# A change to a kernel

A Trainium2 kernel in raw Bass. Each change is traced through the code before it is run; then its result is given, and at the end why.

## The inputs

From the reference program:

~~~python
D_MODEL = 1024
BATCH = 1
SEQ = 512
DEPTH = 1
DEC_BATCH = 8
DEC_SEQ = 16
PAST_LEN = 256
CHUNK = 64
N_META = 16
META_CHUNK = -1
Q_BLOCK = 128
D_CONV = D_MODEL
CONV_W = 3
N_HEADS = 8
D_QK = 64
D_V = 2 * D_QK
D_ATTN = N_HEADS * D_V
PROJ_SIZES = (D_CONV, D_CONV, D_CONV, N_HEADS * 2 * D_QK, N_HEADS * 2 * D_QK, D_ATTN, D_MODEL, D_MODEL)
PROJ_SPLITS = (D_CONV, 2 * D_CONV, 3 * D_CONV, 3 * D_CONV + N_HEADS * 2 * D_QK, 3 * D_CONV + N_HEADS * 4 * D_QK, 3 * D_CONV + N_HEADS * 4 * D_QK + D_ATTN, 3 * D_CONV + N_HEADS * 4 * D_QK + D_ATTN + D_MODEL)
D_PROJ = 3 * D_CONV + N_HEADS * 4 * D_QK + D_ATTN + 2 * D_MODEL
N_GROUPS = 4
EXP_PER_GROUP = 8
N_EXPERTS = N_GROUPS * EXP_PER_GROUP
TOP_K_INNER = 2
D_EXPERT = D_MODEL // 4
ALPHA = (2.0 * DEPTH) ** 0.25
BETA = (8.0 * DEPTH) ** -0.25
LN_EPS = 1e-5
RMS_EPS = 1e-5
kernel_name = 'hybrid_conv_diffattn_hmoe_stream_step'
_drawn_inputs = setup_inputs
def setup_inputs(seed: int = 0) -> dict:
    key = jax.random.key(seed)
    ks = jax.random.split(key, 24)
    nrm = jax.random.normal
    f32 = jnp.float32
    return {
        'x_prompt': nrm(ks[0], (BATCH, SEQ, D_MODEL), f32),
        'x_sample': nrm(ks[1], (DEC_BATCH, DEC_SEQ, D_MODEL), f32),
        'cache_k': nrm(ks[2], (DEPTH, DEC_BATCH, N_META + PAST_LEN, N_HEADS, 2 * D_QK), f32),
        'cache_v': nrm(ks[3], (DEPTH, DEC_BATCH, N_META + PAST_LEN, N_HEADS, D_V), f32),
        'state_conv': nrm(ks[4], (DEPTH, DEC_BATCH, CONV_W - 1, D_CONV), f32),
        'meta_tokens': nrm(ks[5], (N_META, D_MODEL), f32),
        'w_in': nrm(ks[6], (DEPTH, D_MODEL, D_PROJ), f32) * D_MODEL ** -0.5,
        'conv_w': nrm(ks[7], (DEPTH, CONV_W, D_CONV), f32) * CONV_W ** -0.5,
        'lambda_qk': nrm(ks[8], (DEPTH, 4, D_QK), f32) * 0.1,
        'subln_g': 1.0 + 0.02 * nrm(ks[9], (DEPTH, D_V), f32),
        'w_branch': nrm(ks[10], (DEPTH, 2, D_CONV, D_MODEL), f32) * D_CONV ** -0.5,
        'w_out': nrm(ks[11], (DEPTH, D_MODEL, D_MODEL), f32) * (D_MODEL ** -0.5 * BETA),
        'ln1_g': 1.0 + 0.02 * nrm(ks[12], (DEPTH, D_MODEL), f32),
        'ln1_b': 0.02 * nrm(ks[13], (DEPTH, D_MODEL), f32),
        'w_group': nrm(ks[14], (DEPTH, D_MODEL, N_GROUPS), f32) * D_MODEL ** -0.5,
        'b_group': 0.01 * nrm(ks[15], (DEPTH, N_GROUPS), f32),
        'w_router': nrm(ks[16], (DEPTH, D_MODEL, N_EXPERTS), f32) * D_MODEL ** -0.5,
        'b_router': 0.01 * nrm(ks[17], (DEPTH, N_EXPERTS), f32),
        'w_gate_up': nrm(ks[18], (DEPTH, N_EXPERTS, D_MODEL, 2 * D_EXPERT), f32) * D_MODEL ** -0.5,
        'w_down': nrm(ks[19], (DEPTH, N_EXPERTS, D_EXPERT, D_MODEL), f32) * (D_EXPERT ** -0.5 * BETA),
        'ln2_g': 1.0 + 0.02 * nrm(ks[20], (DEPTH, D_MODEL), f32),
        'ln2_b': 0.02 * nrm(ks[21], (DEPTH, D_MODEL), f32),
    }
def setup_inputs(seed=0):
    import zlib
    import numpy as np
    out = dict(_drawn_inputs(seed))
    spreads = {}
    factors = {'subln_g': 6.148, 'b_group': 174.034, 'b_router': 8.0, 'ln2_g': 25.573, 'ln2_b': 23.831}
    for name, (base, spread) in spreads.items():
        noise = np.random.default_rng([zlib.crc32(name.encode()), seed]).standard_normal(out[name].shape)
        drawn = base * np.exp(spread * noise) if base else spread * noise
        out[name] = jnp.asarray(drawn.astype(out[name].dtype))
    for name, factor in factors.items():
        out[name] = (out[name] * factor).astype(out[name].dtype)
    return out
~~~

## The kernel

This version passes the check below. Parts that the changes do not touch are left out, as marked.

~~~python
from contextlib import ExitStack
import concourse.bass as bass
import numpy as np
from concourse import mybir
F32 = mybir.dt.float32
F32R = mybir.dt.float32r
U32 = mybir.dt.uint32
I32 = mybir.dt.int32
ALU = mybir.AluOpType
ACT = mybir.ActivationFunctionType
AX = mybir.AxisListType
P = 128
D = 1024
KT = D // P
META, SEQ, STREAMS, NEW, PAST = 16, 512, 8, 16, 256
SAMPLE = STREAMS * NEW
T = META + SEQ + SAMPLE
TOK = SEQ + SAMPLE
HALF = T // 2
TB = TOK // P
# ... lines 21 to 25 left out
LAM_INIT = 0.2
ALPHA = 2.0 ** 0.25
EPS = 1e-5
# ... lines 29 to 34 stand in the diff
ROUND = 1.5 * 2 ** 23
NONE = 1 << 15
COL = {"h": 0, "bg": D, "cg": 2 * D, "q": 3 * D, "k": 4 * D, "v": 5 * D, "gc": 6 * D, "ga": 7 * D}
UNITS = ["h", "cg", "bg", "gc", "ga", "k", "v", "q"]
NU = len(UNITS)
C_ID, C_SPREAD, C_MASK, C_UPPER = 0, 128, 384, 640
C_GROUP, C_EXPERT, C_BLOCK, C_FIRST, C_SIGN, C_TOKEN, C_COLUMN = 768, 800, 832, 848, 880, 881, 892
C_END = C_COLUMN + P
def constants():
# ... lines 44 to 46 left out
    for g in range(2):
        for r in range(P):
            s, q = 4 * g + r // 32, r % 16
            c[r, C_SPREAD + P * g + 16 * s + q] = 1.0
            c[r, C_MASK + P * g:C_MASK + P * (g + 1)] = np.where(row // 16 == s, 0.0, MASKED)
# ... lines 52 to 61 left out
def wait(eng, sem, value):
    if not isinstance(value, int) or value > 0:
        eng.wait_ge(sem, value)
def slab(nc, ctx, name, floats):
    base = (nc.sbuf_base + 31) // 32 * 32
    ctx.enter_context(nc.sbuf_tensor(name, [P, floats], F32))
    return lambda name, shape, dt, at: nc.alloc_sbuf_tensor_at(name, shape, dt, offset=base + 4 * at)
def project_and_attend(nc, d, keep):
    with ExitStack() as ctx:
        sb = lambda name, shape, dt=F32: ctx.enter_context(nc.sbuf_tensor(name, shape, dt))
        pb = lambda name, shape: ctx.enter_context(nc.psum_tensor(name, shape, F32))
        sem = lambda name: ctx.enter_context(nc.semaphore(name))
        yc, ya, const = keep["yc"], keep["ya"], keep["const"]
        x_hi, x_lo = keep["x_hi"], keep["x_lo"]
        w_raw = sb("w_raw", [P, 2, KT, P])
        w_hi, w_lo = sb("w_hi", [P, 2, KT, P], F32R), sb("w_lo", [P, 2, KT, P], F32R)
# ... lines 78 to 101 left out
        x_rows = [buf[:, 8 * n:8 * n + 8, :].rearrange("p a b -> p (a b)") for buf in (k_cache, v_cache) for n in range(2)]
# ... lines 103 to 107 left out
        square, root, ones, eps, gain = sb("square", [P, TOK]), sb("root", [P, TOK]), sb("ones", [P, P]), sb("eps", [P, 1]), sb("gain", [P, 2])
# ... lines 109 to 114 left out
        ident = const[:, C_ID:C_ID + P]
# ... lines 116 to 121 left out
        s = {n: sem("a_" + n) for n in names}
        x_in = [sem(f"a_x_in{b}") for b in range(TB)]
        w_in_sem = [sem("a_w_in0"), sem("a_w_in1")]
        gate_stored = [sem("a_gate_stored0"), sem("a_gate_stored1")]
        gate_in = [sem("a_gate_in0"), sem("a_gate_in1")]
        evicted = [sem("a_evicted0"), sem("a_evicted1")]
# ... lines 128 to 217 left out
        def _(pe):
# ... lines 219 to 303 left out
            def turn_cache(i, f):
                if f % 2 == 0:
                    bank, full, free, n = bank_t, "t_full", "t_free", fill_t(i, f // 2)
                else:
                    bank, full, free, n = bank_o, "o_full", "o_free", fill_o(i, f // 2) + 1
# ... lines 309 to 437 left out
        def _(act):
# ... lines 439 to 510 left out
            def take_turned(i, b):
                act.wait_ge(s["t_full"], fill_t(i, T_PROMPT + b) + 1)
                act.copy(mixT[:, 0:b + 1, P * b:P * (b + 1)], bank_t[:, 0:P * (b + 1)].rearrange("p (t q) -> p t q", q=P))
                cols = slice(P * b, P * (b + 1))
                act.copy(mixT_meta[0:32, cols], meta_T[b]).then_inc(s["t_free"], 1)
# ... lines 516 to 519 left out
            def take_rows(i, n):
                if n == 0:
                    wait(act, s["kv_stored"], 96 * i)
                rows = (k_rows, v_rows)[n]
# ... lines 524 to 633 left out
        def _(v):
# ... lines 635 to 637 left out
                v.tensor_tensor(w_lo[:, u % 2], w_raw[:, u % 2], w_hi[:, u % 2].bitcast(F32), ALU.subtract).then_inc(s["split_lo"], 1)
# ... lines 639 to 674 left out
            def evict_cg(i):
# ... lines 676 to 687 left out
                for t in (2, 1, 0):
                    tap = taps[:, bass.ds(i, 1), t:t + 1].rearrange("p a b -> p (a b)")
                    to = conv[:, SEQ:TOK].rearrange("p (s q) -> p s q", q=NEW)
# ... lines 691 to 749 left out
            def take_turned(i, b):
                v.wait_ge(s["t_free"], fill_t(i, T_PROMPT + b) + 1)
                cols = slice(P * b, P * (b + 1))
                v.tensor_tensor(mixT_meta[32:64, cols], meta_T[b], mixT_meta[0:32, cols].bitcast(F32),
                                ALU.subtract).then_inc(s["mix_meta_lo"], 1)
                v.tensor_copy(mixT_meta[64:96, cols], mixT_meta[0:32, cols].bitcast(F32)).then_inc(s["mix_meta_copied"], 1)
# ... lines 756 to 765 left out
            def norm(i):
# ... lines 767 to 770 left out
                v.scalar_tensor_tensor(y, y, gain[:, 1:2], root[:], ALU.mult, ALU.mult).then_inc(s["normed"], 1)
            def split_conv():
                for k in range(KT):
                    v.wait_ge(s["yc_hi_done"], k + 1)
                    v.tensor_tensor(x_lo[:, k, 0:TOK], yc[:, k], x_hi[:, k, 0:TOK].bitcast(F32), ALU.subtract).then_inc(s["yc_lo_done"], 1)
            def split_head(k):
                v.wait_ge(s["ya_hi_done"], k + 1)
                v.tensor_tensor(ya_lo[:, k], ya[:, k], ya_hi[:, k].bitcast(F32), ALU.subtract).then_inc(s["ya_lo_done"], 1)
            def evict_branch(br, m, par):
                n = BRANCH[br] + m
                v.wait_ge(s["gate_ready"], KT * br + m + 1)
                for half in range(2):
                    cols = slice(TOK // 2 * half, TOK // 2 * (half + 1))
                    v.wait_ge(s["half_done"], 2 * n + half + 1)
                    to = one(yc, m, cols) if br == 0 else gated[:, cols]
                    v.tensor_tensor(to, bank_u[half][:, 0:TOK // 2], gate[:, par, cols], ALU.mult).then_inc(evicted[half], 1)
            def norm_and_evict(i):
# ... lines 788 to 797 left out
                v.scalar_tensor_tensor(y, y, gain[:, 1:2], root[:], ALU.mult, ALU.mult).then_inc(s["normed"], 1)
# ... lines 799 to 853 left out
            def second_branch(q, par, end):
# ... lines 855 to 859 left out
                if end:
                    v.wait_ge(s["gate_ready"], 2 * KT)
                    for half in range(2):
# ... lines 863 to 866 left out
                        v.tensor_tensor(one(yc, m, cols), gated[:, cols], one(yc, m, cols), ALU.add).then_inc(s["merged_done"], 1)
                        v.wait_ge(s["merged_hi"], m + half + 1)
                        v.tensor_tensor(one(x_lo, m, cols), one(yc, m, cols), one(x_hi, m, cols).bitcast(F32), ALU.subtract)
# ... lines 870 to 872 left out
                v.tensor_tensor(one(yc, m), gated, one(yc, m), ALU.add).then_inc(s["merged_done"], 1)
                v.wait_ge(s["merged_hi"], m + 1)
                v.tensor_tensor(one(x_lo, m), one(yc, m), one(x_hi, m).bitcast(F32), ALU.subtract)
            turns(v, body, second_branch)
def route(nc, d, keep):
    with ExitStack() as ctx:
        sb = lambda name, shape, dt=F32: ctx.enter_context(nc.sbuf_tensor(name, shape, dt))
        sem = lambda name: keep["sem"]("r_" + name)
        m_hi, m_lo, const, h = keep["x_hi"], keep["x_lo"], keep["const"], keep["h"]
        eid, hot, over, expd, weights, soft = keep["eid"], keep["hot"], keep["over"], keep["expd"], keep["weights"], keep["soft"]
        ident = const[:, C_ID:C_ID + P]
        up, down = keep["up_raw"][0], keep["down_raw"][0]
        w_raw = [keep["w_out_raw"][:, k, :] for k in range(2)]
        w_raw += keep["w_out_late"] + [up[:, 2 * k:2 * k + 2, :].rearrange("p a n -> p (a n)") for k in range(3)]
# ... lines 887 to 898 stand in the diff
        ones = sb("ones1", [P, P])
        above_count, spare_f = sb("above_count", [1, EXPERTS, TB - 1]), sb("spare_f", [1, 1])
        column, choice_id = keep["column"], sb("choice_id", [P, 2 * TB])
        work, rank = sb("work", [P, 2, 2, EXPERTS]), sb("rank", [P, 2, TB])
        place, of_block = sb("place", [P, TB, 2, P]), sb("of_block", [P, TB, 2, 2 * EXPERTS])
        empty = sb("empty", [P, 2 * EXPERTS])
        choice, token = keep["choice"], keep["token"]
        ps = keep["ps"]
# ... lines 907 to 922 stand in the diff
            for k in range(2, 4):
                sp.dma_start(x_rows[:, k - 2], d["x_prompt"][0, P * (k - 2):P * (k - 1), :]).then_inc(x_loaded[k - 2], 16)
# ... lines 925 to 934 stand in the diff
            sp.wait_ge(split_lo, KT)
# ... lines 936 to 942 stand in the diff
                sp.dma_start(d["h_rows"][P * b:P * (b + 1), :], h[:, b, :]).then_inc(h_stored[b % 2], 16)
            sp.wait_ge(h_ready, 2 * TB)
            sp.dma_start(d["h_rows"][P * (TB - 1):TOK, :], h[:, TB - 1, :]).then_inc(h_stored[(TB - 1) % 2], 16)
            load_expert(1)
            sp.dma_start(keep["ln2_g"], d["ln2_g"].to_broadcast((P, D))).then_inc(keep["ln2_in"], 16)
# ... lines 948 to 958 stand in the diff
                        pe.matmul(out, m_hi[:, k, rows], w_hi[:, k, cols], start=(k == 0), stop=False)
                        pe.matmul(out, m_lo[:, k, rows], w_hi[:, k, cols], start=False, stop=False)
# ... lines 961 to 985 stand in the diff
                          start=(b == 0), stop=True, skip_group_check=True)
                out = bank_c[:, EXPERTS * (b + 1):EXPERTS * (TB + 1)].rearrange("p (t e) -> p t e", e=EXPERTS)
                pe.matmul(out, ones[:], both[:, b:b + 1, :].to_broadcast((P, TB - b, EXPERTS)),
                          start=False, stop=True, skip_group_check=True).then_inc(prefixed, 1)
            def table(b):
                pe.wait_ge(placed, 2 * (b + 1))
                if b < TB - 1:
                    pe.wait_ge(blocks_placed, b + 1)
                for n in range(2):
                    last = pe.matmul(bank_table[:, 0:2 * EXPERTS], place[:, b, n, :], of_block[:, b, n, :],
                                     start=(b == 0 and n == 0), stop=(b == TB - 1 and n == 1))
                if b == TB - 1:
                    last.then_inc(table_done, 1)
# ... lines 999 to 1027 stand in the diff
                act.wait_ge(w_loaded[k], 16)
                act.copy(w_hi[:, k], w_raw[k]).then_inc(split_hi, 1)
# ... lines 1030 to 1048 stand in the diff
            for x in range(2):
                act.copy(down_hi[:, 0, x, :], down_raw[:, x, :]).then_inc(keep["down_hi_done"], 1)
            act.wait_ge(shifted_ready, TB)
            act.activation(expd[:], shifted[:], ACT.Exp).then_inc(exp_done, 1)
            act.wait_ge(weights_ready, 1)
            act.activation(keep["diag_alpha"], ident, ACT.Copy, scale=ALPHA)
            for b in range(TB):
# ... lines 1056 to 1062 stand in the diff
                for n in range(2):
                    for x, which in enumerate((TB * n + b, b)):
# ... lines 1065 to 1075 stand in the diff
            for j in range(2):
                g.indirect_dma_start(out=keep["rows"][:, j, :], out_offset=None, in_=d["h_rows"],
                                     in_offset=bass.IndirectOffsetOnAxis(ap=token[:, j:j + 1], axis=0),
                                     bounds_check=TOK - 1, oob_is_err=False).then_inc(rows_in[j], 16)
        def vector(v):
            for k in range(KT):
# ... lines 1082 to 1129 stand in the diff
                v.max_index(idx8[:], top8[:], masked[:])
                v.tensor_tensor(shifted[:, b, 4:5], top8[:, 1:2], top8[:, 0:1], ALU.subtract).then_inc(shifted_ready, 1)
                v.drain()
                v.tensor_copy(picks[:, b, :], idx8[:, 0:2]).then_inc(picked, 1)
                v.drain()
                for n in range(2):
                    v.tensor_scalar(hot[:, n, b, :], const[:, C_EXPERT:C_EXPERT + EXPERTS], picks[:, b, n:n + 1], None, ALU.is_equal)
                v.drain()
                v.tensor_tensor(both[:, b, :], hot[:, 0, b, :], hot[:, 1, b, :], ALU.add).then_inc(both_ready, 1)
            def select(b0, b1):
                n = b1 - b0
                v.wait_ge(prefixed, b1)
                ahead = bank_c[:, EXPERTS * b0:EXPERTS * b1].rearrange("p (a b e) -> p a b e", a=1, e=EXPERTS).to_broadcast((P, 2, n, EXPERTS))
                v.tensor_tensor(work[:, :, 0:n, :], hot[:, :, b0:b1, :], ahead, ALU.mult)
                v.drain()
                v.tensor_reduce(rank[:, :, b0:b1], work[:, :, 0:n, :], AX.X, ALU.add)
                v.drain()
# ... lines 1147 to 1165 stand in the diff
            v.drain()
            v.tensor_tensor(soft[:, 2, :], soft[:, 0, :], soft[:, 1, :], ALU.mult)
            v.drain()
            v.reciprocal(weights[:, 0, :], soft[:, 2, :])
# ... lines 1170 to 1174 left out
            v.scalar_tensor_tensor(token[:, 0:EXPERTS], bank_table[:, EXPERTS:2 * EXPERTS], -1.0, empty[:, EXPERTS:2 * EXPERTS], ALU.add, ALU.add).then_inc(token_ready, 1)
            v.scalar_tensor_tensor(choice[:, 0:EXPERTS], bank_table[:, 0:EXPERTS], -1.0, empty[:, 0:EXPERTS], ALU.add, ALU.add)
            v.tensor_copy(over[:], bank_c[:, 0:EXPERTS * (TB + 1)].rearrange("p (b e) -> p b e", e=EXPERTS))
            v.drain()
            v.tensor_tensor(above_count[:], over[0:1, TB:TB + 1, :].rearrange("p a e -> p e a").to_broadcast((1, EXPERTS, TB - 1)),
                            const[0:1, C_FIRST + 1:C_FIRST + TB].rearrange("p (a x) -> p a x", a=1).to_broadcast((1, EXPERTS, TB - 1)), ALU.is_gt)
            v.drain()
            v.tensor_reduce(spare_f[:], above_count[:], AX.XY, ALU.add)
# ... lines 1183 to 1185 left out
            for x in range(3):
                t = slice(2 * x, 2 * x + 2)
                v.wait_ge(keep["up_hi_done"], x + 1)
                v.tensor_tensor(up_lo[:, t, :], keep["up_raw"][0][:, t, :], up_hi[:, t, :].bitcast(F32), ALU.subtract).then_inc(keep["up_lo_done"], 1)
        return {"sync": sync, "tensor": tensor, "scalar": scalar, "gpsimd": gpsimd, "vector": vector}
def run_experts(nc, d, keep):
    with ExitStack() as ctx:
        sb = lambda name, shape, dt=F32: ctx.enter_context(nc.sbuf_tensor(name, shape, dt))
        sem = lambda name: keep["sem"]("e_" + name)
        const, eid = keep["const"], keep["eid"]
        ident = const[:, C_ID:C_ID + P]
        up_raw, down_raw, (up_hi, up_lo), (down_hi, down_lo) = keep["up_raw"], keep["down_raw"], keep["up_parts"], keep["down_parts"]
        rows, y_rows = keep["rows"], keep["y_rows"]
# ... lines 1199 to 1205 left out
        two = lambda n: [sem(n + "0"), sem(n + "1")]
        rows_in, y_stored = keep["rows_in"], two("y_stored")
        up_in, down_in, up_hi_done, up_lo_done, down_hi_done, down_lo_done = (
            keep[n] for n in ("up_in", "down_in", "up_hi_done", "up_lo_done", "down_hi_done", "down_lo_done"))
        (up_used, down_used, x_turned, x_hi_done, x_lo_done,
         silu_done, act_done, a_turned, a_hi_done, a_lo_done, y_taken) = (sem(n) for n in (
             "up_used", "down_used", "x_turned",
             "x_hi_done", "x_lo_done", "silu_done", "act_done", "a_turned", "a_hi_done", "a_lo_done", "y_taken"))
        spare_laid, spare_table, spare_ready = (sem(n) for n in ("spare_laid", "spare_table", "spare_ready"))
# ... lines 1215 to 1226 left out
        free = y_rows[:].rearrange("p a n -> p (a n)")
        cut = lambda at, n: free[:, at:at + n]
        place = cut(0, 2 * TB * P).rearrange("p (n b c) -> p n b c", n=2, c=P)
# ... lines 1230 to 1245 left out
        def sync(sp):
            def body(j, n, par, first, left):
# ... lines 1248 to 1257 left out
                wait(sp, up_lo_done, 4 * j - 4)
                sp.dma_start(up_raw[par][:].rearrange("p (a b) n -> p a (b n)", b=2), up).then_inc(up_in[par], 16)
                wait(sp, down_lo_done, 2 * j - 2)
# ... lines 1261 to 1267 left out
        def gpsimd(g):
            def gather(j):
                wait(g, x_turned, 2 * (j - 1))
# ... lines 1271 to 1290 left out
        def tensor(pe):
            def turn_rows(j, n, par):
                pe.wait_ge(rows_in[par], 16 * (n + 1))
                for half in range(2):
                    wait(pe, x_lo_done, 2 * j - 1 + half)
                    for k in range(4):
                        kk = 4 * half + k
# ... lines 1298 to 1366 left out
        def scalar(act):
            def split_up(j, n, par, parts=range(4)):
                act.wait_ge(up_in[par], 16 * (n + 1))
                for x in parts:
                    wait(act, up_used, 4 * j - 3 + x)
                    act.copy(up_hi[:, 2 * x:2 * x + 2, :], up_raw[par][:, 2 * x:2 * x + 2, :]).then_inc(up_hi_done, 1)
# ... lines 1373 to 1414 left out
        def vector(v):
            def split_up(j, par, parts=range(4)):
                for x in parts:
                    v.wait_ge(up_hi_done, 4 * j + x + 1)
                    s = slice(2 * x, 2 * x + 2)
                    v.tensor_tensor(up_lo[:, s, :], up_raw[par][:, s, :], up_hi[:, s, :].bitcast(F32), ALU.subtract).then_inc(up_lo_done, 1)
# ... lines 1421 to 1506 left out
def combine(nc, d, keep):
    with ExitStack() as ctx:
        sb = lambda name, shape, dt=F32: ctx.enter_context(nc.sbuf_tensor(name, shape, dt))
        sem = lambda name: keep["sem"]("c_" + name)
        h = keep["h"]
        ln_g, ln_b, small_in = keep["ln2_g"], keep["ln2_b"], keep["ln2_in"]
        diag, diag_alpha = keep["diag"], keep["diag_alpha"]
        stats, mv, scratch, eps = keep["stats2"], keep["mv2"], keep["scratch2"], keep["eps2"]
# ... lines 1515 to 1517 left out
        summed, var_ready, root_done, taken, scaled, rescaled, y_ready, last_ready, y_stored = (sem(n) for n in (
            "summed", "var_ready", "root_done", "taken", "scaled", "rescaled", "y_ready", "last_ready", "y_stored"))
        halves = [slice(512 * x, 512 * (x + 1)) for x in range(2)]
# ... lines 1521 to 1560 left out
        def vector(v):
# ... lines 1562 to 1568 left out
            def center(b):
                y = picked[:, b, 0, :]
                if b < LAST:
                    v.scalar_tensor_tensor(y, bank_y[b % 4], mv[:, b, 0:1], ln_g, ALU.subtract, ALU.mult).then_inc(taken, 1)
                else:
                    for cols in halves:
                        v.scalar_tensor_tensor(y[:, cols], bank_y[b % 4][:, cols], mv[:, b, 0:1], ln_g[:, cols], ALU.subtract, ALU.mult)
                v.wait_ge(root_done, b + 1)
                v.reciprocal(scratch[:, b, 1:2], scratch[:, b, 0:1])
                v.drain()
                if b < LAST:
                    v.sem_inc(scaled, 1)
                else:
                    for cols in halves:
                        v.scalar_tensor_tensor(y[:, cols], y[:, cols], scratch[:, b, 1:2], ln_b[:, cols], ALU.mult, ALU.add).then_inc(last_ready, 1)
# ... lines 1584 to 1588 left out
def program(nc, d):
    with ExitStack() as ctx:
        sb = lambda name, shape, dt=F32: ctx.enter_context(nc.sbuf_tensor(name, shape, dt))
        x_place = slab(nc, ctx, "x_slab", 2 * KT * T)
        x_hi, x_lo = x_place("x_hi", [P, KT, T], F32R, 0), x_place("x_lo", [P, KT, T], F32R, KT * T)
        keep = {"x_hi": x_hi, "x_lo": x_lo, "const": sb("const_sb", [P, C_COLUMN]), "yc": sb("yc", [P, KT, TOK]), "ya": sb("ya", [P, KT, TOK]),
                "weights": sb("weights", [P, 2, TB]), "soft": sb("soft", [P, 3, TB]), "expd": sb("expd", [P, TB, 8]), "eid": sb("eid", [1, SPARE + 1], I32),
                "choice": sb("choice", [P, BLOCKS], U32), "token": sb("token", [P, BLOCKS], U32)}
# ... lines 1597 to 1600 left out
        sem = lambda name: ctx.enter_context(nc.semaphore(name))
# ... lines 1602 to 1606 left out
        free = keep["ya"][:].rearrange("p k t -> p (k t)")
        keep["w_out_late"] = [free[:, D * k:D * (k + 1)] for k in range(3)]
        keep.update(ln2_g=free[:, 0:D], ln2_b=free[:, D:2 * D], ln2_in=sem("ln2_in"))
        late = free[:, 3 * D:5 * D]
        small = sb("small2", [P, TB * 18 + 1])
        keep.update(diag=late[:, 0:2 * TB * P].rearrange("p (b n c) -> p b n c", b=TB, n=2), diag_alpha=late[:, 2 * TB * P:2 * TB * P + P],
                    diag_ready=sem("diag_ready"), spare_counted=sem("spare_counted"), sem=sem,
                    stats2=small[:, 0:12 * TB].rearrange("p (b x) -> p b x", b=TB), mv2=small[:, 12 * TB:14 * TB].rearrange("p (b x) -> p b x", b=TB),
                    scratch2=small[:, 14 * TB:18 * TB].rearrange("p (b x) -> p b x", b=TB), eps2=small[:, 18 * TB:18 * TB + 1])
# ... lines 1616 to 1619 left out
        with nc.sbuf_tensor("hot", [P, 2, TB, EXPERTS], F32) as hot, nc.sbuf_tensor("over", [P, TB + 1, EXPERTS], F32) as over, \
                nc.sbuf_tensor("column", [P, P], F32) as column, \
                nc.sbuf_tensor("first_up", [P, KT, 512], F32) as up, nc.sbuf_tensor("first_down", [P, 2, D], F32) as down, \
                nc.sbuf_tensor("w_hi_space", [P, KT * D], F32R) as w_hi, nc.sbuf_tensor("w_lo_space", [P, KT * D], F32R) as w_lo:
# ... lines 1624 to 1667 left out
    for name, shape in OUTPUTS.items():
# ... lines 1669 to 1672 left out
~~~

## The check

Each version is built for the chip and then run in the instruction-level simulator with its race detector on. The run must end, and the outputs must be finite and agree with the reference within bounds. A version can fail by a data race, a semaphore race, a deadlock, NaN or inf, wrong values, a read of memory that it has not written, or a refusal by the build. The simulator fills memory that was never written with NaN and refuses most reads of bytes that still belong to an earlier tile. The race detector takes semaphore waits and drains, with what follows from them, as order. Queue order serves between TensorE's matmuls and transposes, except in the row-tile case below; on another engine it does not order a compute instruction's write after an earlier compute instruction's read, whatever the distance. It also counts as data races, when nothing orders them, two engines on one PSUM bank and 32-partition quadrant, reads included; two matmuls from different row tiles of one tiling mode into one bank and quadrant; and two Pool instructions in which different Q7 cores both read or both write the same 16 partitions, the cores being counted from each operand's start partition. A wait on an engine's compute instruction covers its earlier compute instructions. Most reads of SBUF or PSUM bytes last written under another tensor's name are refused, padding included.

## Change 1, to the kernel above

~~~diff
--- before.py
+++ after.py
@@ -29,6 +29,7 @@
 SCALE = 64 ** -0.5
 MASKED = -1e30
 EXPERTS, PER_GROUP, GROUPS = 32, 8, 4
+ROUTED, ROUTED_AT = 8 + EXPERTS, 8
 DE = 256
 SPARE = (2 * TOK) // (P + 1)
 BLOCKS = EXPERTS + SPARE
@@ -887,12 +888,14 @@
         w_hi, w_lo = (keep[n][:].rearrange("p (k n) -> p k n", n=D) for n in ("w_hi_space", "w_lo_space"))
         x_rows = sb("rx_rows", [P, 2, D])
         free = keep["ya"][:].rearrange("p k t -> p (k t)")
-        pre, hT = free[:, 0:2 * D].rearrange("p (b n) -> p b n", n=D), free[:, 2 * D:3 * D].rearrange("p (k c) -> p k c", k=KT)
+        pre, preT = free[:, 0:2 * D].rearrange("p (b n) -> p b n", n=D), free[:, 2 * D:3 * D].rearrange("p (k c) -> p k c", k=KT)
         ln_g, ln_b = free[:, 3 * D:4 * D], free[:, 4 * D:5 * D]
-        w_router, b_router = sb("w_router_sb", [P, KT, 36]), sb("b_router_sb", [P, 36])
-        stats, mv, scratch, eps = sb("stats", [P, 12]), sb("mv", [P, 2]), sb("scratch1", [P, 4]), sb("eps1", [P, 1])
-        logits = sb("logits", [P, EXPERTS])
-        group8, top8, idx8 = sb("group8", [P, 8]), sb("top8", [P, 8]), sb("idx8", [P, 8], U32)
+        w_router, b_router, ln_rows = sb("w_router_sb", [P, KT, ROUTED]), sb("b_router_sb", [P, ROUTED]), sb("ln_rows", [2 * KT, P])
+        w_scaled = sb("w_scaled", [P, KT, ROUTED])
+        folded, fold_in = sb("folded", [P, 2, ROUTED]), sb("fold_in", [P, 2, ROUTED])
+        stats, mv, root, rstd, eps = sb("stats", [P, 12]), sb("mv", [P, TB, 2]), sb("root1", [P, TB]), sb("rstd", [P, TB]), sb("eps1", [P, 1])
+        raw_logits, logits = sb("raw_logits", [P, ROUTED]), sb("logits", [P, ROUTED])
+        top8, idx8 = sb("top8", [P, 8]), sb("idx8", [P, 8], U32)
         group_f, picks = sb("group_f", [P, 1]), sb("picks", [P, TB, 2])
         masked, both = sb("masked", [P, EXPERTS]), sb("both", [P, TB, EXPERTS])
         shifted = sb("shifted", [P, TB, 8])
@@ -907,16 +910,21 @@
         bank = [[ps(0), ps(1)], [ps(6), ps(5)]]
         bank_h, bank_l, bank_c = [ps(2), ps(3)], ps(4), ps(7)
         bank_table = bank[1][0]
-        tile_logits = lambda b: bank_l[:, 64 * b:64 * b + 36] if b < TB - 1 else bank_h[0][:, 0:36]
+        tile_logits = lambda b: bank_l[:, 64 * b:64 * b + ROUTED] if b < TB - 1 else bank_h[0][:, 0:ROUTED]
+        weighted_bias = place[:].rearrange("p b n c -> p (b n c)")[:, 0:KT * ROUTED].rearrange("p (k n) -> p k n", k=KT)
         w_loaded, rows_in = keep["w_out_in"], keep["rows_in"]
         x_loaded, h_stored = ([sem(f"{n}{x}") for x in range(2)] for n in ("x_loaded", "h_stored"))
-        small_in, split_hi, split_lo, out_done, taken = (sem(n) for n in ("small_in", "split_hi", "split_lo", "out_done", "taken"))
-        var_ready, root_done, h_ready, h_turned, h_taken, logits_done, logits_taken = (sem(n) for n in (
-            "var_ready", "root_done", "h_ready", "h_turned", "h_taken", "logits_done", "logits_taken"))
+        small_in, split_hi, split_lo, strip_done, pre_ready = (sem(n) for n in ("small_in", "split_hi", "split_lo", "strip_done", "pre_ready"))
+        var_ready, root_done, rstd_ready, h_ready, pre_turned, turned_taken, logits_done, logits_taken = (sem(n) for n in (
+            "var_ready", "root_done", "rstd_ready", "h_ready", "pre_turned", "turned_taken", "logits_done", "logits_taken"))
+        centered, rescaled = sem("centered"), sem("rescaled")
+        halves = [slice(512 * x, 512 * (x + 1)) for x in range(2)]
+        ln_turned, fold_ready, fold_done = sem("ln_turned"), sem("fold_ready"), sem("fold_done")
+        ln_columns = bank_c[:, 2 * ROUTED:2 * ROUTED + 2 * KT]
         picked, shifted_ready, both_ready, prefixed, blocks_placed, placed, table_done, token_ready, consts_done = (sem(n) for n in (
             "picked", "shifted_ready", "both_ready", "prefixed", "blocks_placed", "placed", "table_done", "token_ready", "consts_done"))
         exp_done, weights_ready = sem("exp_done"), sem("weights_ready")
-        SMALL = 16 * 7
+        SMALL = 16 * 9
         def sync(sp):
             for k in range(5, KT):
                 sp.dma_start(w_raw[k], d["w_out"][0, P * k:P * (k + 1), :]).then_inc(w_loaded[k], 16)
@@ -925,10 +933,12 @@
             sp.dma_start(column[:], d["const"][:, C_COLUMN:C_END]).then_inc(small_in, 16)
             sp.dma_start(ln_g, d["ln1_g"].to_broadcast((P, D))).then_inc(small_in, 16)
             sp.dma_start(ln_b, d["ln1_b"].to_broadcast((P, D))).then_inc(small_in, 16)
-            sp.dma_start(b_router[:, 0:4], d["b_group"].to_broadcast((P, 4))).then_inc(small_in, 16)
-            sp.dma_start(b_router[:, 4:36], d["b_router"].to_broadcast((P, 32))).then_inc(small_in, 16)
-            sp.dma_start(w_router[:, :, 0:4], d["w_group"][0].rearrange("(k p) n -> p k n", p=P)).then_inc(small_in, 16)
-            sp.dma_start(w_router[:, :, 4:36], d["w_router"][0].rearrange("(k p) n -> p k n", p=P)).then_inc(small_in, 16)
+            sp.dma_start(b_router[:, 0:GROUPS], d["b_group"].to_broadcast((P, GROUPS))).then_inc(small_in, 16)
+            sp.dma_start(b_router[:, ROUTED_AT:ROUTED], d["b_router"].to_broadcast((P, EXPERTS))).then_inc(small_in, 16)
+            sp.dma_start(w_router[:, :, 0:GROUPS], d["w_group"][0].rearrange("(k p) n -> p k n", p=P)).then_inc(small_in, 16)
+            sp.dma_start(w_router[:, :, ROUTED_AT:ROUTED], d["w_router"][0].rearrange("(k p) n -> p k n", p=P)).then_inc(small_in, 16)
+            for x, name in enumerate(("ln1_g", "ln1_b")):
+                sp.dma_start(ln_rows[KT * x:KT * (x + 1), :], d[name].rearrange("o (k p) -> (o k) p", p=P)).then_inc(small_in, 16)
             def load_expert(e):
                 sp.dma_start(keep["up_raw"][e][:].rearrange("p (a b) n -> p a (b n)", b=2), d["w_gate_up"][0, e].rearrange("(a p b) n -> p a (b n)", p=P, b=2)).then_inc(keep["up_in"][e], 16)
                 sp.dma_start(keep["down_raw"][e][:], d["w_down"][0, e].rearrange("(k p) n -> p k n", p=P)).then_inc(keep["down_in"][e], 16)
@@ -936,7 +946,7 @@
             load_expert(0)
             for b in range(2, TB):
                 src = d["x_prompt"][0, P * b:P * (b + 1), :] if b < QB else d["x_sample"].rearrange("s q d -> (s q) d")
-                sp.wait_ge(taken, b - 1)
+                sp.wait_ge(pre_ready, 2 * (b - 1))
                 sp.dma_start(x_rows[:, b % 2], src).then_inc(x_loaded[b % 2], 16)
             for b in range(TB - 1):
                 sp.wait_ge(h_ready, 2 * (b + 1))
@@ -948,11 +958,21 @@
             sp.dma_start(keep["ln2_b"], d["ln2_b"].to_broadcast((P, D))).then_inc(keep["ln2_in"], 16)
         def tensor(pe):
             def out_rows(b):
-                wait(pe, taken, b - 1)
+                wait(pe, pre_ready, 2 * (b - 1))
+                rows = slice(P * b, P * (b + 1))
                 for k in range(KT):
-                    if k == 6 and b > 0:
-                        turn_h(b - 1)
-                    rows = slice(P * b, P * (b + 1))
+                    if b == 0 and k == 6:
+                        turn_ln()
+                    if b == 1 and k == 2:
+                        fold()
+                    if b > 1 and k == 1:
+                        prefix(b - 2)
+                    if b > 0 and k == 3:
+                        turn(b - 1, 0)
+                        turn(b - 1, 1)
+                    if b > 0 and k == 6:
+                        router(b - 1, 0)
+                        router(b - 1, 1)
                     strips = [(bank[b % 2][x][:], slice(512 * x, 512 * (x + 1))) for x in range(2)]
                     pe.wait_ge(split_hi, k + 1)
                     for out, cols in strips:
@@ -961,25 +981,51 @@
                     pe.wait_ge(split_lo, k + 1)
                     for out, cols in strips:
                         last = pe.matmul(out, m_hi[:, k, rows], w_lo[:, k, cols], start=False, stop=(k == KT - 1))
-                last.then_inc(out_done, 1)
-            def turn_h(b):
-                wait(pe, h_taken, 2 * b)
-                for half in range(2):
-                    pe.wait_ge(h_ready, 2 * b + half + 1)
-                    for k in range(4):
-                        kk = 4 * half + k
-                        last = pe.transpose(bank_h[half][:, P * k:P * (k + 1)], h[:, b, P * kk:P * (kk + 1)], ident)
-                    last.then_inc(h_turned, 1)
-            def router(b):
-                if b == 0:
-                    pe.wait_ge(small_in, SMALL)
-                elif b < TB - 1:
+                        if k == KT - 1:
+                            last.then_inc(strip_done, 1)
+            def out_rows_by_strip(b):
+                wait(pe, pre_ready, 2 * (b - 1))
+                rows = slice(P * b, P * (b + 1))
+                for x in range(2):
+                    out, cols = bank[b % 2][x][:], slice(512 * x, 512 * (x + 1))
+                    for k in range(KT):
+                        if x == 0 and k == 1:
+                            prefix(b - 2)
+                        if x == 0 and k == 3:
+                            turn(b - 1, 0)
+                            turn(b - 1, 1)
+                        if x == 0 and k == 6:
+                            router(b - 1, 0)
+                            router(b - 1, 1)
+                        if x == 1 and k == 5:
+                            prefix(b - 1)
+                        if x == 1 and k == 6:
+                            turn(b, 0)
+                        pe.matmul(out, m_hi[:, k, rows], w_hi[:, k, cols], start=(k == 0), stop=False)
+                        pe.matmul(out, m_lo[:, k, rows], w_hi[:, k, cols], start=False, stop=False)
+                        last = pe.matmul(out, m_hi[:, k, rows], w_lo[:, k, cols], start=False, stop=(k == KT - 1))
+                    last.then_inc(strip_done, 1)
+            def turn_ln():
+                pe.wait_ge(small_in, SMALL)
+                pe.transpose(ln_columns, ln_rows[:], ident[0:2 * KT, 0:2 * KT]).then_inc(ln_turned, 1)
+            def fold():
+                pe.wait_ge(fold_ready, 1)
+                pe.matmul(bank_c[:, 0:2 * ROUTED], ones[:], fold_in[:].rearrange("p x n -> p (x n)"), start=True, stop=True).then_inc(fold_done, 1)
+            def turn(b, half):
+                wait(pe, turned_taken, 2 * b)
+                pe.wait_ge(pre_ready, 2 * b + half + 1)
+                for k in range(4):
+                    kk = 4 * half + k
+                    last = pe.transpose(bank_h[half][:, P * k:P * (k + 1)], pre[:, b % 2, P * kk:P * (kk + 1)], ident)
+                last.then_inc(pre_turned, 1)
+            def router(b, half):
+                if half == 0 and 0 < b < TB - 1:
                     pe.wait_ge(logits_taken, b)
-                for k in range(KT):
-                    if k % 4 == 0:
-                        pe.wait_ge(h_taken, 2 * b + k // 4 + 1)
-                    last = pe.matmul(tile_logits(b), hT[:, k, :], w_router[:, k, :], start=(k == 0), stop=(k == KT - 1))
-                last.then_inc(logits_done, 1)
+                pe.wait_ge(turned_taken, 2 * b + half + 1)
+                for k in range(4 * half, 4 * half + 4):
+                    last = pe.matmul(tile_logits(b), preT[:, k, :], w_scaled[:, k, :], start=(k == 0), stop=(k == KT - 1))
+                if half == 1:
+                    last.then_inc(logits_done, 1)
             def prefix(b):
                 pe.wait_ge(both_ready, b + 1)
                 pe.matmul(bank_c[:, EXPERTS * b:EXPERTS * (b + 1)], const[:, C_UPPER:C_UPPER + P], both[:, b, :],
@@ -999,29 +1045,23 @@
             def keep_busy(n):
                 for _ in range(n):
                     pe.matmul(ps(5), w_lo[:, KT - 1, 0:P], w_lo[:, KT - 1, 0:512], start=True, stop=True)
-            for b in range(TB):
+            for b in range(TB - 1):
                 out_rows(b)
-                if b > 0:
-                    router(b - 1)
-                if b == 0:
-                    pe.wait_ge(consts_done, 1)
-                if b > 1:
-                    prefix(b - 2)
-            pe.wait_ge(taken, TB - 1)
+            out_rows_by_strip(TB - 1)
+            router(TB - 1, 0)
             table(0)
             table(1)
-            keep_busy(9)
-            turn_h(TB - 1)
-            router(TB - 1)
-            keep_busy(5)
-            prefix(TB - 2)
+            keep_busy(1)
+            turn(TB - 1, 1)
+            keep_busy(2)
+            router(TB - 1, 1)
             table(2)
-            keep_busy(6)
+            table(3)
+            keep_busy(11)
             prefix(TB - 1)
             keep_busy(4)
-            table(TB - 2)
             table(TB - 1)
-            keep_busy(22)
+            keep_busy(19)
             keep["keep_busy"] = keep_busy
         def scalar(act):
             for k in range(KT):
@@ -1030,19 +1070,32 @@
             up_raw, down_raw, (up_hi, _), (down_hi, _) = keep["up_raw"][0], keep["down_raw"][0], keep["up_parts"], keep["down_parts"]
             def split_up(x):
                 act.copy(up_hi[:, 2 * x:2 * x + 2, :], up_raw[:, 2 * x:2 * x + 2, :]).then_inc(keep["up_hi_done"], 1)
+            def take_turned(b, half):
+                act.wait_ge(pre_turned, 2 * b + half + 1)
+                wait(act, logits_done, b)
+                act.copy(preT[:, 4 * half:4 * half + 4, :], bank_h[half][:].rearrange("p (k c) -> p k c", k=4)).then_inc(turned_taken, 1)
+            def take_root(b):
+                act.wait_ge(var_ready, b + 1)
+                act.activation(root[:, b:b + 1], mv[:, b, 1:2], ACT.Sqrt, bias=eps[:, 0:1], scale=1.0).then_inc(root_done, 1)
+            def rescale(b):
+                act.wait_ge(rstd_ready, b + 1)
+                for x, cols in enumerate(halves):
+                    act.wait_ge(centered, 2 * b + x + 1)
+                    act.activation(h[:, b, cols], h[:, b, cols], ACT.Copy, scale=rstd[:, b:b + 1]).then_inc(rescaled, 1)
             act.wait_ge(consts_done, 1)
-            for b in range(TB):
-                if b == TB - 1:
-                    act.wait_ge(out_done, TB)
-                    act.wait_ge(keep["up_in"][0], 16)
-                    split_up(0)
-                    split_up(1)
-                act.wait_ge(var_ready, b + 1)
-                act.activation(scratch[:, 0:1], mv[:, 1:2], ACT.Sqrt, bias=eps[:, 0:1], scale=1.0).then_inc(root_done, 1)
-                for half in range(2):
-                    act.wait_ge(h_turned, 2 * b + half + 1)
-                    wait(act, logits_done, b)
-                    act.copy(hT[:, 4 * half:4 * half + 4, :], bank_h[half][:].rearrange("p (k c) -> p k c", k=4)).then_inc(h_taken, 1)
+            for b in range(TB - 1):
+                take_root(b)
+                take_turned(b, 0)
+                take_turned(b, 1)
+                rescale(b)
+            take_turned(TB - 1, 0)
+            act.wait_ge(strip_done, 2 * TB)
+            act.wait_ge(keep["up_in"][0], 16)
+            split_up(0)
+            take_turned(TB - 1, 1)
+            take_root(TB - 1)
+            rescale(TB - 1)
+            split_up(1)
             split_up(2)
             split_up(3)
             act.wait_ge(keep["down_in"][0], 16)
@@ -1056,7 +1109,7 @@
                 for n in range(2):
                     last = act.activation(keep["diag"][:, b, n, :], ident, ACT.Copy, scale=weights[:, n, b:b + 1])
             last.then_inc(keep["diag_ready"], 1)
-            act.activation(scratch[:, 2:3], scratch[:, 0:1], ACT.Silu)
+            act.activation(root[:, 0:1], rstd[:, 0:1], ACT.Silu)
         def gpsimd(g):
             def blocks(b):
                 g.wait_ge(picked, b + 1)
@@ -1065,11 +1118,17 @@
                         last = g.tensor_scalar(of_block[:, b, n, EXPERTS * x:EXPERTS * (x + 1)], const[:, C_EXPERT:C_EXPERT + EXPERTS],
                                                picks[:, b, n:n + 1], choice_id[:, which:which + 1], ALU.is_equal, ALU.mult)
                 last.then_inc(blocks_placed, 1)
-            for b in range(TB - 2):
+            def add_bias(b):
+                for x, cols in enumerate(halves):
+                    g.wait_ge(rescaled, 2 * b + x + 1)
+                    g.tensor_tensor(h[:, b, cols], h[:, b, cols], ln_b[:, cols], ALU.add).then_inc(h_ready, 1)
+            g.wait_ge(small_in, SMALL)
+            for b in range(TB - 1):
+                add_bias(b)
                 blocks(b)
-            g.wait_ge(out_done, TB)
+            g.wait_ge(strip_done, 2 * TB)
             g.memset(keep["rows"][:], 0.0)
-            blocks(TB - 2)
+            add_bias(TB - 1)
             g.wait_ge(h_stored[0], 48)
             g.wait_ge(h_stored[1], 32)
             g.wait_ge(token_ready, 1)
@@ -1082,48 +1141,75 @@
                 v.wait_ge(split_hi, k + 1)
                 v.tensor_tensor(w_lo[:, k], w_raw[k], w_hi[:, k].bitcast(F32), ALU.subtract).then_inc(split_lo, 1)
             v.memset(ones[:], 1.0)
-            v.memset(group8[:], MASKED)
             v.memset(shifted[:], 0.0)
             v.tensor_scalar(choice_id[:], const[:, C_TOKEN:C_TOKEN + 2 * TB], 1.0, None, ALU.add)
             v.memset(keep["eps2"], EPS)
             v.memset(eps[:], EPS).then_inc(consts_done, 1)
             v.wait_ge(small_in, SMALL)
-            halves = [slice(512 * x, 512 * (x + 1)) for x in range(2)]
+            def fold():
+                v.memset(b_router[:, GROUPS:ROUTED_AT], MASKED)
+                v.memset(w_scaled[:], 0.0)
+                v.memset(weighted_bias, 0.0)
+                v.drain()
+                v.wait_ge(ln_turned, 1)
+                for cols in (slice(0, GROUPS), slice(ROUTED_AT, ROUTED)):
+                    shape = (P, KT, cols.stop - cols.start)
+                    for x, to in enumerate((w_scaled[:], weighted_bias)):
+                        v.tensor_tensor(to[:, :, cols], w_router[:, :, cols], ln_columns[:, KT * x:KT * (x + 1)].rearrange("p (k a) -> p k a", a=1).to_broadcast(shape), ALU.mult)
+                v.drain()
+                v.tensor_reduce(fold_in[:, 0, :], w_scaled[:].rearrange("p k n -> p n k"), AX.X, ALU.add)
+                v.tensor_reduce(fold_in[:, 1, :], weighted_bias.rearrange("p k n -> p n k"), AX.X, ALU.add)
+                v.drain()
+                v.sem_inc(fold_ready, 1)
+            def take_fold():
+                v.wait_ge(fold_done, 1)
+                v.tensor_scalar(folded[:, 0, :], bank_c[:, 0:ROUTED], -1.0, None, ALU.mult)
+                v.tensor_tensor(folded[:, 1, :], bank_c[:, ROUTED:2 * ROUTED], b_router[:], ALU.add)
+                v.drain()
+            def add_rows(b, x):
+                cols = halves[x]
+                v.wait_ge(strip_done, 2 * b + x + 1)
+                v.scalar_tensor_tensor(pre[:, b % 2, cols], x_rows[:, b % 2, cols], ALPHA, bank[b % 2][x][:], ALU.mult, ALU.add).then_inc(pre_ready, 1)
+            def count_rows(b, x):
+                v.bn_stats(stats[:, 6 * x:6 * x + 6], pre[:, b % 2, halves[x]])
+            def variance(b):
+                v.drain()
+                v.bn_aggr(mv[:, b, :], stats[:]).then_inc(var_ready, 1)
+            def invert(b):
+                v.wait_ge(root_done, b + 1)
+                v.reciprocal(rstd[:, b:b + 1], root[:, b:b + 1]).then_inc(rstd_ready, 1)
+                v.drain()
+            def center(b, x):
+                cols = halves[x]
+                v.scalar_tensor_tensor(h[:, b, cols], pre[:, b % 2, cols], mv[:, b, 0:1], ln_g[:, cols], ALU.subtract, ALU.mult).then_inc(centered, 1)
             def norm(b):
-                v.wait_ge(out_done, b + 1)
                 v.wait_ge(x_loaded[b % 2], 16 * (b // 2 + 1))
-                p = pre[:, b % 2, :]
-                for strip, cols in enumerate(halves):
-                    last = v.scalar_tensor_tensor(p[:, cols], x_rows[:, b % 2, cols], ALPHA, bank[b % 2][strip][:], ALU.mult, ALU.add)
-                last.then_inc(taken, 1)
-                v.drain()
-                for x, cols in enumerate(halves):
-                    v.bn_stats(stats[:, 6 * x:6 * x + 6], p[:, cols])
-                v.drain()
-                v.bn_aggr(mv[:], stats[:]).then_inc(var_ready, 1)
-                v.drain()
-                for cols in halves:
-                    v.scalar_tensor_tensor(p[:, cols], p[:, cols], mv[:, 0:1], ln_g[:, cols], ALU.subtract, ALU.mult)
-                v.wait_ge(root_done, b + 1)
-                v.reciprocal(scratch[:, 1:2], scratch[:, 0:1])
-                v.drain()
-                for cols in halves:
-                    v.scalar_tensor_tensor(h[:, b, cols], p[:, cols], scratch[:, 1:2], ln_b[:, cols], ALU.mult, ALU.add).then_inc(h_ready, 1)
+                for x in range(2):
+                    add_rows(b, x)
+                v.drain()
+                for x in range(2):
+                    count_rows(b, x)
+                variance(b)
+                v.drain()
+                center(b, 0)
+                invert(b)
+                center(b, 1)
             def pick(b):
                 v.wait_ge(logits_done, b + 1)
-                v.tensor_tensor(group8[:, 0:GROUPS], tile_logits(b)[:, 0:GROUPS], b_router[:, 0:GROUPS], ALU.add)
-                v.tensor_tensor(logits[:], tile_logits(b)[:, GROUPS:GROUPS + EXPERTS], b_router[:, GROUPS:GROUPS + EXPERTS], ALU.add).then_inc(logits_taken, 1)
-                v.drain()
-                v.max(top8[:], group8[:])
-                v.drain()
-                v.max_index(idx8[:], top8[:], group8[:])
-                v.tensor_tensor(shifted[:, b, 0:GROUPS], group8[:, 0:GROUPS], top8[:, 0:1].to_broadcast((P, GROUPS)), ALU.subtract)
+                v.scalar_tensor_tensor(raw_logits[:], folded[:, 0, :], mv[:, b, 0:1], tile_logits(b), ALU.mult, ALU.add).then_inc(logits_taken, 1)
+                v.drain()
+                v.scalar_tensor_tensor(logits[:], raw_logits[:], rstd[:, b:b + 1], folded[:, 1, :], ALU.mult, ALU.add)
+                v.drain()
+                v.max(top8[:], logits[:, 0:8])
+                v.drain()
+                v.max_index(idx8[:], top8[:], logits[:, 0:8])
+                v.tensor_tensor(shifted[:, b, 0:GROUPS], logits[:, 0:GROUPS], top8[:, 0:1].to_broadcast((P, GROUPS)), ALU.subtract)
                 v.drain()
                 v.tensor_copy(group_f[:], idx8[:, 0:1])
                 v.drain()
                 v.tensor_scalar(masked[:], const[:, C_GROUP:C_GROUP + EXPERTS], group_f[:, 0:1], MASKED, ALU.not_equal, ALU.mult)
                 v.drain()
-                v.tensor_tensor(masked[:], masked[:], logits[:], ALU.add)
+                v.tensor_tensor(masked[:], masked[:], logits[:, ROUTED_AT:ROUTED], ALU.add)
                 v.drain()
                 v.max(top8[:], masked[:])
                 v.drain()
@@ -1147,19 +1233,35 @@
                 for b in range(b0, b1):
                     for x in range(2):
                         v.tensor_scalar(place[:, b, x, :], column[:], rank[:, x, b:b + 1], None, ALU.is_equal).then_inc(placed, 1)
+            fold()
             norm(0)
-            for b in range(1, TB):
+            take_fold()
+            pick(0)
+            for b in range(1, TB - 1):
                 norm(b)
-                if b > 1:
-                    select(b - 2, b - 1)
-                pick(b - 1)
-            pick(TB - 1)
+                select(b - 1, b)
+                pick(b)
+            last = TB - 1
+            v.wait_ge(x_loaded[last % 2], 16 * (last // 2 + 1))
+            add_rows(last, 0)
+            v.drain()
+            count_rows(last, 0)
+            select(last - 1, last)
+            add_rows(last, 1)
+            v.drain()
+            count_rows(last, 1)
+            variance(last)
+            v.drain()
+            center(last, 0)
+            invert(last)
+            center(last, 1)
+            pick(last)
             b = TB - 1
             for n in range(2):
                 for x, which in enumerate((TB * n + b, b)):
                     v.tensor_scalar(of_block[:, b, n, EXPERTS * x:EXPERTS * (x + 1)], const[:, C_EXPERT:C_EXPERT + EXPERTS],
                                     picks[:, b, n:n + 1], choice_id[:, which:which + 1], ALU.is_equal, ALU.mult)
-            select(TB - 2, TB)
+            select(TB - 1, TB)
             v.wait_ge(exp_done, 1)
             v.tensor_reduce(soft[:, 0, :], expd[:, :, 0:GROUPS], AX.X, ALU.add)
             v.tensor_scalar(soft[:, 1, :], expd[:, :, 4], 1.0, None, ALU.add)
~~~

### Trace

**Step 1. Inventory, in diff order.**
- Constants: `ROUTED` = 40, `ROUTED_AT` = 8.
- Allocations: `hT` becomes `preT` over `ya`. `w_router` is 40 wide. New are `ln_rows`, `w_scaled`, `folded`, `fold_in`, `root`, `rstd` and `raw_logits`; `mv` is now per tile; `group8` is gone.
- Banks and semaphores: `tile_logits` is 40 wide, `weighted_bias` lies over `place`, `ln_columns` is `bank_c[:, 80:96]`. `out_done`/`taken` become `strip_done`/`pre_ready`. `SMALL` = 144.
- sync: router loads are split at column 8, with two `ln_rows` loads.
- tensor: turns `pre` instead of `h`, adds `fold`, a last tile by strip, and a new tail.
- scalar: `take_root`, `take_turned`, `rescale` of `h` in place; the last Silu uses `root`/`rstd`.
- gpsimd: `add_bias` now reads `ln_b` and produces `h_ready`.
- vector: `fold`, `take_fold`, split `norm`, new `pick`, last tile unrolled.

**Step 2. Loads and count.** The increments on `small_in` are `column`, `ln_g`, `ln_b`, two for `b_router`, two for `w_router` and two for `ln_rows`: nine, matching 16 * 9. Columns 4:8 of `w_router` are never written. Are they read? The products run only over `slice(0, GROUPS)` and `slice(ROUTED_AT, ROUTED)`, and `w_scaled` and `weighted_bias` are zeroed before a drain. `b_router[:, 4:8]` is set to MASKED. No unwritten byte is read.

**Step 3. Arithmetic of the folded router.** Row k of `ln_rows` holds gain 128k..128k+127. Transposed, column k at partition p is gain[128k+p], the layout of `w_router`. The ones matmul sums over partitions, so `folded[:,0]` = -sum(gW) and `folded[:,1]` = sum(bW) + router bias. `raw = -sum*mean + pre.gW`, then times `rstd` plus `folded[:,1]`. That equals the normalized row times W. Columns 4:8 give -1e30, so `top8` over eight columns picks a real group. The values hold.

**Step 4. Does `bank_c` survive its three users?** `turn_ln` writes 80:96 and Vector reads it after `ln_turned`. `fold` on PE waits on `fold_ready`, which a drained `sem_inc` gives. `prefix(0)` starts with `start=True` after `both_ready` 1, which comes in `pick(0)`, after `take_fold` and its drain. For middle trip b=2, `select(1,2)` reads before `pick(2)` raises `both_ready` to 3, which `prefix(2)` needs. PE writes and Vector reads do not meet there.

**Step 5. Could the queues deadlock?** First trips: PE tile 0 reaches k=6 and turns the gain rows; Vector folds, then runs `norm(0)`. PE tile 1 folds at k=2, turns tile 0 at k=3 and routes at k=6, so `take_fold` and `pick(0)` proceed. Middle, b=2: `norm(2)` gives `pre_ready` 6. `select(1,2)` needs `prefixed` 2, issued in `out_rows(3)` at k=1, whose entry needs only 4. Last tile: `add_rows(4,0)` waits for `strip_done` 9. `select(3,4)` needs `prefix(3)`, at x=1, k=5, which needs `both_ready` 4 from `pick(3)`. `turn(4,0)` needs `pre_ready` 9, already given. Scalar's `take_turned(4,1)` needs `pre_ready` 10, which does not depend on Scalar. Every wait is reachable.

**Step 6. Other PSUM banks.** Tile 4's logits use `bank_h[0][:, 0:40]`. `router(4,0)` waits for `turned_taken` 9, after Scalar's copy of that bank. `bank_l` is rewritten for tile b only after `logits_taken` b. `table(0)` writes `ps(6)` and `keep_busy` writes `ps(5)`, both last read for tile 3. PE has passed `pre_ready` 8 in `turn(3,1)`. Strip 0 of tile 4 is read from `ps(0)` while PE fills `ps(1)`. No bank conflict appears.

**Step 7. `pre`, `preT`, `place`.** `add_rows(b)` overwrites `pre[:, b % 2]`. PE's turn of tile b-2 lies in tile b-1's matmuls, covered by `strip_done` 2b+1, and Vector's `center(b-2)` has drains behind it. `preT` waits on `logits_done` b. `place` is rewritten in `select`, after `fold`'s reduces and drains. These close.

**Step 8. Who now reads `ln_b`, and who reuses its bytes?** `ln_b` is `free[:, 4096:5120]` of `ya`. In `program`, `late = free[:, 3 * D:5 * D]`, `diag` is `late[:, 0:1280]` and `diag_alpha` is `late[:, 1280:1408]`. In `free` that is 3072:4352 and 4352:4480. So `diag` for b=4 covers `ln_b[:, 0:256]`, and `diag_alpha` covers `ln_b[:, 256:384]`.

The writer is Scalar: after `act.wait_ge(weights_ready, 1)` it runs `act.activation(keep["diag_alpha"], ...)` and the diag loop. Before the change Vector itself read `ln_b` in `norm(4)`, ahead of its own work for the weights. Now the reader is Pool: `g.tensor_tensor(h[:, b, cols], h[:, b, cols], ln_b[:, cols], ALU.add)`, with b=4, x=0 reading `ln_b[:, 0:512]`.

**Step 9. Is there an order from that Pool read to the Scalar write?** Pool's signal from the read is `h_ready` 9 and 10. The printed waits on `h_ready` are all in sync. Scalar's waits after `rescale(4)` are `up_in`/`down_in`, `shifted_ready` 5 and `weights_ready` 1. Vector's path to the weights waits on `logits_done` 5, `prefixed` 5 and `exp_done`. PE's waits reach Pool only through `blocks_placed`, at most 4 for `table(3)`, and `blocks(3)` precedes `add_bias(4)` in Pool's queue. `rescaled` orders Scalar before Pool, the wrong direction. Lines 1170 to 1174 are left out, but they are unchanged and served code where Vector produced `h_ready`; nothing printed suggests a wait on Pool there.

The Pool read and the Scalar write are therefore unordered, even if Pool usually finishes first in time. The overlap is certain: 384 floats per partition.

**Step 10. Remaining users of `ya`.** `ln_g` is read by Vector in `center(4)` before `weights_ready`, so it is ordered. The `ln2_g`/`ln2_b` loads over `pre` follow `h_ready` 10, which follows `rescaled`, the last turns and the centers. Growth of the allocations is under 3 KiB; the total cannot be formed, since lines 1602 to 1606 are left out.

**Step 11. Weighing.** Values, semaphores and PSUM hold. The one fault found is the moved read of `ln_b` by Pool for tile 4 against Scalar's `diag_alpha` and `diag` writes over the same bytes, with no wait between. A detector that counts only semaphores and drains should report it. A lesser risk is the unseen space total. The forecast is a data race.

Verdict before the run: it fails with a data race (chance of passing: 10 in 100).

### Result

The version failed with a data race.

~~~text
RaceCondition: Single-core race (core 0)
WRITE(ya) without proper synchronization with prior op READ(ya) which is Pool instruction #33, but this WRITE is only synchronized with Pool instructions through #31.
Prior Instruction I-8556 :  PL TensorTensor wait:S[r_rescaled]>=9 out=[dt.float32@yc_set+4096:[[5120, 128], [1, 512]]] in=[dt.float32@yc_set+4096:[[5120, 128], [1, 512]], dt.float32@ya_set+4096:[[5120, 128], [1, 512]]] op=AluOpType.add  update:S[r_h_ready]++1
Current Instruction I-7982 : ACT Activation wait:S[r_weights_ready]>=1 out=[dt.float32@ya_set+4352:[[5120, 128], [1, 128]]] in=[dt.float32@const_sb_set:[[892, 128], [1, 128]], 0, 1.189207115002721, 0] func=ActivationFunctionType.Copy 
~~~

## Trying a fix

Steps 8 and 9 found it. READ(ya) at `ya_set+4096` is `add_bias(4)`, x=0; the WRITE at `ya_set+4352` is `diag_alpha`. Scalar's order reaches Pool instruction #31, not #33. Scalar needs `h_ready` 10 before its first write there; one wait also covers the `diag` loop.

~~~diff
--- before.py
+++ after.py
@@ -1105,4 +1105,5 @@
             act.activation(expd[:], shifted[:], ACT.Exp).then_inc(exp_done, 1)
             act.wait_ge(weights_ready, 1)
+            act.wait_ge(h_ready, 2 * TB)
             act.activation(keep["diag_alpha"], ident, ACT.Copy, scale=ALPHA)
             for b in range(TB):
~~~

Only Pool raises `h_ready`, twice per tile, so 10 covers every read of `ln_b` before `diag_alpha` and `diag` are written. Pool's last adds need `strip_done` 10 and `rescaled` 10, both reached before Scalar's new wait, so no cycle forms. A later reader of `h` that waits on `diag_ready` also gains the order behind Pool. No space is added. A second fault in the left-out phases remains possible. Chance of passing: 84 in 100.

The patched version passed the check.

The run confirms that one wait closes the race; the patched version was not run on a chip. The patch cures the fault and keeps the change. "Scalar needs `h_ready` 10" asks one too many for these bytes: the overlap ends within x=0's half, so 9 would order it. The wait gives up overlap of Scalar's diagonals with Pool's x=1 add and, since it stands before the loop, of the `diag` writes for b=0 to 3, which miss `ln_b`.

## Why change 1 failed

The check and the message decide it: across engines only waits and drains, with what follows from them, are order. Before the change Vector itself read `ln_b` in `norm`, ahead of its later work towards the weights, so the wait for the weights covered that read. The architecture page of the Trainium skill calls unsynchronised access a real hazard. On a chip an early write would put values of a scaled identity into the bias, though Pool would likely finish first (not run).

The trace in hindsight. The moved read in step 8 and the missing path in step 9 decided it. Step 5 is false in "which does not depend on Scalar": `add_rows(4,1)` stands behind `select(3,4)`, which needs `pick(3)` and so Scalar's `turned_taken` 8 and `root_done` 4. Those are earlier Scalar instructions, so no cycle follows. Step 9 is false in "Scalar's waits after `rescale(4)` are `up_in`/`down_in`": the `up_in` wait stands before `rescale(4)`; of the two only `down_in` follows. Step 9 guessed that the left-out lines hold no wait on Pool; the result settles that they give Scalar no order behind a Pool instruction after #31. Step 10's space doubt is settled too, since the version was built and run, and the patched version passed.

To carry over. When a change moves the last read of a buffer to another engine, find every later tensor laid over those bytes and check that its writer is ordered after the new reader too, by a wait of its own or by what follows from other waits.
